# Transformer encoder layer with differential attention, retention heads and squared-ReLU MLP

A Trainium2 kernel in Tile, and a series of changes to it. Each change is traced through the code, then its result is given.

The kernel runs one encoder layer over 2048 rows of 1024 features in five phases, each with its own SBUF and PSUM pools, and passes most data between phases through DRAM scratch tiles. The first phase normalises and transposes `x` into `hTh` and `hTl` and multiplies by seven 512-column blocks of `w_in`; the next two compute retention and differential attention, and the last two apply `w_out` and the MLP with residuals. Most matrix products split each fp32 operand into a high and a low `F32R` part and add three matmuls in PSUM through `mm3`. ScalarE does the table functions and many PSUM copies, VectorE the arithmetic and reductions, GpSimd elementwise work on SBUF, and the sync queue the DMAs. The tile framework records every overlapping read and write of a tile and places the semaphores; each tag of a pool owns a fixed number of slots.

## The inputs

The reference program's inputs, by name, type and shape:

~~~text
x: float32 [1, 2048, 1024]
norm1_g: float32 [1, 1024]
w_in: float32 [1, 1024, 3584]
q_norm_g: float32 [1, 64]
k_norm_g: float32 [1, 64]
lambda_q1: float32 [1, 4, 64]
lambda_k1: float32 [1, 4, 64]
lambda_q2: float32 [1, 4, 64]
lambda_k2: float32 [1, 4, 64]
diff_out_g: float32 [1, 512]
ret_decay_fwd: float32 [1, 8]
ret_decay_bwd: float32 [1, 8]
ret_gn_g: float32 [1, 512]
w_out: float32 [1, 1024, 1024]
norm2_g: float32 [1, 1024]
w_mlp1: float32 [1, 1024, 4096]
w_mlp2: float32 [1, 4096, 1024]
~~~

## The kernel

This version passes the check below.

~~~python
from contextlib import ExitStack
import concourse.bass as bass
import concourse.tile as tile
from concourse import mybir
from concourse._compat import with_exitstack
from concourse.masks import make_identity
F32 = mybir.dt.float32
F32R = mybir.dt.float32r
F16 = mybir.dt.float16
AF = mybir.ActivationFunctionType
ALU = mybir.AluOpType
AX = mybir.AxisListType
PSUM = bass.MemoryType.PSUM
DRAM = bass.MemoryType.DRAM
P = 128
S = 2048
DM = 1024
KT = DM // P
NT = S // P
NG = S // 512
DFF = 4096
DH = 4
RH = 8
C = 128
EPS = 1e-6
LAM_INIT = 0.2
SLOPES = [2.0 ** (-8.0 * (h + 1) / DH) for h in range(DH)]
def mm3(nc, out, ah, al, bh, bl, first, last):
    nc.tensor.matmul(out, ah, bh, start=first, stop=False)
    nc.tensor.matmul(out, ah, bl, start=False, stop=False)
    nc.tensor.matmul(out, al, bh, start=False, stop=last)
def split_sbuf(nc, hi, lo, src, eng_hi, eng_lo):
    if eng_hi == "act":
        nc.scalar.activation(hi, src, AF.Copy)
    elif eng_hi == "pool":
        nc.gpsimd.tensor_scalar(hi, src, 1.0, 1.0, op0=ALU.mult, op1=ALU.mult)
    else:
        nc.vector.tensor_copy(hi, src)
    e = nc.gpsimd if eng_lo == "pool" else nc.vector
    e.tensor_tensor(out=lo, in0=src, in1=hi.bitcast(F32), op=ALU.subtract)
def split_psum(nc, hi, lo, src, scale=None):
    if scale is None:
        nc.scalar.activation(hi, src, AF.Copy)
        nc.vector.tensor_tensor(out=lo, in0=src, in1=hi.bitcast(F32), op=ALU.subtract)
    else:
        nc.scalar.activation(hi, src, AF.Copy, scale=scale)
        nc.vector.scalar_tensor_tensor(
            out=lo, in0=src, scalar=scale, in1=hi.bitcast(F32), op0=ALU.mult, op1=ALU.subtract
        )
def rsqrt_mean(nc, pool, st, n, eps_t, w):
    v = pool.tile([P, w], F32, tag="rsv", name="rsv")
    t = pool.tile([P, w], F32, tag="rst", name="rst")
    nc.vector.tensor_scalar(v[:], st, 1.0 / n, EPS, op0=ALU.mult, op1=ALU.add)
    nc.scalar.activation(st, st, AF.Sqrt, bias=eps_t[:], scale=1.0 / n)
    nc.vector.reciprocal(st, st)
    nc.vector.scalar_tensor_tensor(out=t[:], in0=v[:], scalar=-0.5, in1=st, op0=ALU.mult, op1=ALU.mult)
    nc.vector.tensor_tensor(out=t[:], in0=t[:], in1=st, op=ALU.mult)
    nc.vector.scalar_tensor_tensor(out=st, in0=t[:], scalar=1.5, in1=st, op0=ALU.add, op1=ALU.mult)
@with_exitstack
def encoder(ctx: ExitStack, tc: tile.TileContext, a: dict, out: bass.AP, dbg=None):
    nc = tc.nc
    x, w_in, w_out, w1, w2 = a["x"], a["w_in"], a["w_out"], a["w_mlp1"], a["w_mlp2"]
    x = x.rearrange("b s d -> (b s) d")
    out = out.rearrange("b s d -> (b s) d")
    w_in, w_out, w1, w2 = (w.rearrange("l k n -> (l k) n") for w in (w_in, w_out, w1, w2))
    cp = ctx.enter_context(tc.tile_pool(name="const", bufs=1))
    dr = ctx.enter_context(tc.tile_pool(name="scratch", bufs=1, space=DRAM))
    def const(shape, name, dt=F32):
        return cp.tile(shape, dt, tag=name, name=name)
    def scratch(shape, name, dt=F32):
        return dr.tile(shape, dt, tag=name, name=name)
    qh_d, ql_d, kh_d, kl_d = (
        [scratch([P, S], f"{n}{h}", F32R) for h in range(DH)] for n in ("qhd", "qld", "khd", "kld")
    )
    vh_d, vl_d = (scratch([S, 512], n, F32R) for n in ("vhd", "vld"))
    rq_d, rk_d = ([scratch([P, S], f"{n}{p}") for p in range(4)] for n in ("rqd", "rkd"))
    rv_d, gate_d = (scratch([S, 512], n) for n in ("rvd", "gated"))
    at_d = [scratch([S, P], f"atd{h}") for h in range(DH)]
    y_d = [scratch([S, P], f"yd{p}") for p in range(4)]
    x1_d = scratch([S, DM], "x1d")
    kstack = ExitStack()
    kp = kstack.enter_context(tc.tile_pool(name="ktmp", bufs=1))
    ident = const([P, P], "ident")
    make_identity(nc, ident[:])
    eps_t = const([P, 1], "eps")
    nc.vector.memset(eps_t[:], EPS)
    g1 = const([P, KT], "g1")
    g2 = const([P, KT], "g2")
    with nc.allow_non_contiguous_dma(reason="small vectors"):
        nc.sync.dma_start(g1[:], a["norm1_g"].rearrange("l (k p) -> p (l k)", p=P))
        nc.sync.dma_start(g2[:], a["norm2_g"].rearrange("l (k p) -> p (l k)", p=P))
        qg = const([P, 1], "qg")
        kg = const([P, 1], "kg")
        for c in range(2):
            for t, s in ((qg, a["q_norm_g"]), (kg, a["k_norm_g"])):
                nc.sync.dma_start(t[c * 64 : (c + 1) * 64, :], s.rearrange("l d -> d l"))
        dog = const([P, 512], "dog")
        nc.sync.dma_start(dog[:], a["diff_out_g"].to_broadcast([P, 512]))
        gng = const([P, 512], "gng")
        nc.sync.dma_start(gng[:], a["ret_gn_g"].to_broadcast([P, 512]))
        dec = const([P, 24], "dec")
        df, db = a["ret_decay_fwd"], a["ret_decay_bwd"]
        nc.sync.dma_start(dec[:, 0:8], df.to_broadcast([P, 8]))
        nc.sync.dma_start(dec[:, 8:16], db.to_broadcast([P, 8]))
        for half in range(2):
            rows = slice(half * 64, half * 64 + 64)
            for j, s in ((16, df), (20, db)):
                sel = s.rearrange("l (p two) -> l p two", two=2)[:, :, half]
                nc.sync.dma_start(dec[rows, j : j + 4], sel.to_broadcast([64, 4]))
        lv = kp.tile([P, 4, 256], F32, tag="lv", name="lv")
        for i, n in enumerate(("lambda_q1", "lambda_k1", "lambda_q2", "lambda_k2")):
            src = a[n].rearrange("l h d -> l (h d)")
            nc.sync.dma_start(lv[:, i, :], src.to_broadcast([P, 256]))
    nc.vector.tensor_scalar(qg[:], qg[:], -0.125, None, op0=ALU.mult)
    nc.vector.tensor_scalar(dog[:], dog[:], 1.0 - LAM_INIT, None, op0=ALU.mult)
    nlam = const([P, DH], "nlam")
    lp = kp.tile([P, 2, DH, 64], F32, tag="lp", name="lp")
    ls = const([P, 2, DH], "ls")
    for i in range(2):
        nc.vector.tensor_tensor(
            out=lp[:, i].rearrange("p h d -> p (h d)"), in0=lv[:, 2 * i], in1=lv[:, 2 * i + 1], op=ALU.mult
        )
    nc.vector.tensor_reduce(out=ls[:], in_=lp[:], axis=AX.X, op=ALU.add)
    nc.scalar.activation(ls[:], ls[:], AF.Exp)
    nc.vector.tensor_tensor(out=nlam[:], in0=ls[:, 1], in1=ls[:, 0], op=ALU.subtract)
    nc.vector.tensor_scalar(nlam[:], nlam[:], -LAM_INIT, None, op0=ALU.add)
    lg = const([P, 24], "lg")
    t0, t1, t2 = (const([P, 24], f"lgt{i}") for i in range(3))
    nc.vector.tensor_scalar(t0[:], dec[:], -1.0, None, op0=ALU.mult)
    nc.vector.tensor_tensor(out=t0[:], in0=t0[:], in1=dec[:], op=ALU.min)
    nc.scalar.activation(t0[:], t0[:], AF.Exp)
    nc.vector.tensor_scalar(t1[:], t0[:], 2.0, None, op0=ALU.add)
    nc.vector.reciprocal(t1[:], t1[:])
    nc.vector.tensor_tensor(out=t0[:], in0=t0[:], in1=t1[:], op=ALU.mult)
    nc.vector.tensor_tensor(out=t1[:], in0=t0[:], in1=t0[:], op=ALU.mult)
    nc.vector.tensor_scalar(t2[:], t1[:], 1.0 / 17, 1.0 / 15, op0=ALU.mult, op1=ALU.add)
    for k in (13, 11, 9, 7, 5, 3, 1):
        nc.vector.tensor_tensor(out=t2[:], in0=t2[:], in1=t1[:], op=ALU.mult)
        nc.vector.tensor_scalar(t2[:], t2[:], 1.0 / k, None, op0=ALU.add)
    nc.vector.tensor_tensor(out=t2[:], in0=t2[:], in1=t0[:], op=ALU.mult)
    nc.vector.tensor_scalar(t0[:], dec[:], 0.0, None, op0=ALU.min)
    nc.vector.scalar_tensor_tensor(
        out=lg[:], in0=t2[:], scalar=-2.0, in1=t0[:], op0=ALU.mult, op1=ALU.add
    )
    col = const([P, P], "col")
    nc.gpsimd.iota(col[:], pattern=[[1, P]], base=0, channel_multiplier=0, allow_small_or_imprecise_dtypes=True)
    prow = const([P, 1], "prow")
    nc.gpsimd.iota(prow[:], pattern=[[0, 1]], base=0, channel_multiplier=1, allow_small_or_imprecise_dtypes=True)
    rel = const([P, P], "rel")
    nc.vector.tensor_scalar(rel[:], col[:], prow[:], None, op0=ALU.subtract)
    relf = const([P, P], "relf")
    relb = const([P, P], "relb")
    nc.vector.tensor_scalar(relf[:], rel[:], 0.0, None, op0=ALU.max)
    nc.vector.tensor_scalar(relb[:], rel[:], -1.0, 0.0, op0=ALU.mult, op1=ALU.max)
    wpos = const([P, 2], "wpos")
    nc.vector.tensor_scalar(wpos[:, 0:1], prow[:], -1.0, C - 1.0, op0=ALU.mult, op1=ALU.add)
    nc.vector.tensor_copy(wpos[:, 1:2], prow[:])
    wf = const([P, RH], "wf")
    wb = const([P, RH], "wb")
    nc.vector.tensor_scalar(wf[:], lg[:, 0:8], wpos[:, 0:1], None, op0=ALU.mult)
    nc.vector.tensor_scalar(wb[:], lg[:, 8:16], wpos[:, 1:2], None, op0=ALU.mult)
    nc.scalar.activation(wf[:], wf[:], AF.Exp)
    nc.scalar.activation(wb[:], wb[:], AF.Exp)
    gch = const([P, 8], "gch")
    nc.scalar.activation(gch[:], lg[:, 16:24], AF.Exp, scale=float(C))
    bmask = const([P, P], "bmask")
    nc.gpsimd.memset(bmask[:], 0.0)
    nc.gpsimd.memset(bmask[0:64, 0:64], 1.0)
    nc.gpsimd.memset(bmask[64:128, 64:128], 1.0)
    kstack.close()
    with ExitStack() as ph:
        hp = ph.enter_context(tc.tile_pool(name="hT", bufs=1))
        wp = ph.enter_context(tc.tile_pool(name="wst", bufs=4))
        wr = ph.enter_context(tc.tile_pool(name="wring", bufs=5))
        tp = ph.enter_context(tc.tile_pool(name="tmp1", bufs=2))
        pt = ph.enter_context(tc.tile_pool(name="ps_t1", bufs=3, space=PSUM))
        pm = ph.enter_context(tc.tile_pool(name="ps_m1", bufs=5, space=PSUM))
        hTh = [hp.tile([P, KT, 512], F32R, tag=f"hTh{g}", name=f"hTh{g}") for g in range(NG)]
        hTl = [hp.tile([P, KT, 512], F32R, tag=f"hTl{g}", name=f"hTl{g}") for g in range(NG)]
        ss = cp.tile([P, NT], F32, tag="ss1", name="ss1")
        for g in range(NG):
            xts = []
            for t in range(4):
                tt = g * 4 + t
                xt = wp.tile([P, DM], F32, tag="wst", name="xt")
                nc.sync.dma_start(xt[:], x[tt * P : (tt + 1) * P, :])
                sq = tp.tile([P, DM], F16, tag="ev", name="sq", bufs=2)
                nc.scalar.activation(sq[:], xt[:], AF.Square, accum_out=ss[:, tt : tt + 1])
                xts.append(xt)
            sl = ss[:, g * 4 : g * 4 + 4]
            rsqrt_mean(nc, tp, sl, DM, eps_t, 4)
            for t in range(4):
                nc.vector.tensor_scalar(xts[t][:], xts[t][:], ss[:, g * 4 + t : g * 4 + t + 1], None, op0=ALU.mult)
            for k in range(KT):
                ps = pt.tile([P, 512], F32, tag="pt", name="pt")
                for t in range(4):
                    nc.tensor.transpose(ps[:, t * P : (t + 1) * P], xts[t][:, k * P : (k + 1) * P], ident[:])
                split_psum(nc, hTh[g][:, k], hTl[g][:, k], ps[:], g1[:, k : k + 1])
        blocks = [("rq", 3), ("rk", 4), ("rv", 5), ("rg", 6), ("q", 0), ("k", 1), ("v", 2)]
        for what, blk in blocks:
            wh, wl = [], []
            for k0 in range(0, KT, 2):
                th = wr.tile([P, 2, 512], F32R, tag="wh", name="wh")
                tl = wr.tile([P, 2, 512], F32R, tag="wl", name="wl")
                st = wp.tile([P, 2, 512], F32, tag="wst", name="wst")
                nc.sync.dma_start(
                    st[:],
                    w_in[k0 * P : (k0 + 2) * P, blk * 512 : (blk + 1) * 512].rearrange("(k p) n -> p k n", p=P),
                )
                split_sbuf(nc, th[:], tl[:], st[:], "pool", "dve")
                wh += [th[:, i] for i in range(2)]
                wl += [tl[:, i] for i in range(2)]
            if what in ("rq", "rk"):
                dst = rq_d if what == "rq" else rk_d
                for ft in range(4):
                    fs = slice(ft * P, (ft + 1) * P)
                    for g in range(NG):
                        ps = pm.tile([P, 512], F32, tag="pm", name="pm")
                        for k in range(KT):
                            mm3(nc, ps[:], wh[k][:, fs], wl[k][:, fs], hTh[g][:, k], hTl[g][:, k], k == 0, k == KT - 1)
                        ev = tp.tile([P, 512], F32, tag="ev", name="ev", bufs=2)
                        nc.scalar.activation(ev[:], ps[:], AF.Copy, scale=1.0 if what == "rq" else 0.125)
                        nc.sync.dma_start(dst[ft][:, g * 512 : (g + 1) * 512], ev[:])
                continue
            for tt in range(NT):
                g, ts = tt // 4, slice(tt % 4 * P, tt % 4 * P + P)
                rows = slice(tt * P, (tt + 1) * P)
                ps = pm.tile([P, 512], F32, tag="pm", name="pm")
                for k in range(KT):
                    mm3(nc, ps[:], hTh[g][:, k, ts], hTl[g][:, k, ts], wh[k], wl[k], k == 0, k == KT - 1)
                if what == "rv":
                    ev = tp.tile([P, 512], F32, tag="ev", name="ev", bufs=2)
                    nc.scalar.activation(ev[:], ps[:], AF.Copy)
                    nc.sync.dma_start(rv_d[rows, :], ev[:])
                elif what == "rg":
                    sg = tp.tile([P, 512], F32, tag="sg", name="sg")
                    ev = tp.tile([P, 512], F32, tag="ev", name="ev", bufs=2)
                    nc.scalar.activation(sg[:], ps[:], AF.Sigmoid)
                    nc.vector.tensor_tensor(out=sg[:], in0=ps[:], in1=sg[:], op=ALU.mult)
                    nc.gpsimd.tensor_tensor(out=ev[:], in0=sg[:], in1=gng[:], op=ALU.mult)
                    nc.sync.dma_start(gate_d[rows, :], ev[:])
                elif what == "v":
                    hi = tp.tile([P, 512], F32R, tag="hi", name="hi", bufs=1)
                    lo = tp.tile([P, 512], F32R, tag="lo", name="lo", bufs=1)
                    split_psum(nc, hi[:], lo[:], ps[:])
                    nc.sync.dma_start(vh_d[rows, :].bitcast(F32), hi[:].bitcast(F32))
                    nc.sync.dma_start(vl_d[rows, :].bitcast(F32), lo[:].bitcast(F32))
                else:
                    sg = tp.tile([P, 512], F32, tag="sg", name="sg")
                    st8 = tp.tile([P, 8], F32, tag="st8", name="st8")
                    nc.scalar.activation(sg[:], ps[:], AF.Square)
                    nc.vector.tensor_reduce(
                        out=st8[:], in_=sg[:].rearrange("p (c d) -> p c d", d=64), axis=AX.X, op=ALU.add
                    )
                    rsqrt_mean(nc, tp, st8[:], 64, eps_t, 8)
                    qn = tp.tile([P, 512], F32, tag="sg", name="qn")
                    nc.vector.tensor_tensor(
                        out=qn[:].rearrange("p (c d) -> p c d", d=64),
                        in0=ps[:].rearrange("p (c d) -> p c d", d=64),
                        in1=st8[:].unsqueeze(2).to_broadcast([P, 8, 64]),
                        op=ALU.mult,
                    )
                    pq = pt.tile([P, 512], F32, tag="pt", name="pt")
                    for h in range(4):
                        nc.tensor.transpose(pq[:, h * P : (h + 1) * P], qn[:, h * P : (h + 1) * P], ident[:])
                    hi = tp.tile([P, 512], F32R, tag="hi", name="hi", bufs=1)
                    lo = tp.tile([P, 512], F32R, tag="lo", name="lo", bufs=1)
                    split_psum(nc, hi[:], lo[:], pq[:], (qg if what == "q" else kg)[:])
                    dh, dl = (qh_d, ql_d) if what == "q" else (kh_d, kl_d)
                    for h in range(4):
                        nc.sync.dma_start(dh[h][:, rows].bitcast(F32), hi[:, h * P : (h + 1) * P].bitcast(F32))
                        nc.sync.dma_start(dl[h][:, rows].bitcast(F32), lo[:, h * P : (h + 1) * P].bitcast(F32))
    with ExitStack() as ph:
        bp = ph.enter_context(tc.tile_pool(name="ret1", bufs=1))
        rp = ph.enter_context(tc.tile_pool(name="ret2", bufs=2))
        pr_t = ph.enter_context(tc.tile_pool(name="ps_rt", bufs=2, space=PSUM))
        pr_k = ph.enter_context(tc.tile_pool(name="ps_rk", bufs=2, space=PSUM))
        pr_s = ph.enter_context(tc.tile_pool(name="ps_rs", bufs=2, space=PSUM))
        pr_y = ph.enter_context(tc.tile_pool(name="ps_ry", bufs=2, space=PSUM))
        qds = [bp.tile([P, NT, 2, C], F32, tag=f"qd{i}", name=f"qd{i}") for i in range(2)]
        for qd in qds:
            nc.gpsimd.memset(qd[0:64, :, 1, :], 0.0)
            nc.gpsimd.memset(qd[64:128, :, 0, :], 0.0)
        for pr in range(4):
            qd = qds[pr % 2]
            kT = rp.tile([P, S], F32, tag="kT", name="kT")
            qT = rp.tile([P, S], F32, tag="qT", name="qT")
            v = rp.tile([P, NT, P], F32, tag="rv", name="rv")
            nc.sync.dma_start(kT[:], rk_d[pr][:, :])
            nc.sync.dma_start(v[:], rv_d[:, pr * P : (pr + 1) * P].rearrange("(t p) d -> p t d", p=P))
            nc.sync.dma_start(qT[:], rq_d[pr][:, :])
            for half in range(2):
                rs = slice(half * 64, half * 64 + 64)
                nc.sync.dma_start(qd[rs, :, half, :], rq_d[pr][rs, :].rearrange("p (t c) -> p t c", c=C))
            dm = rp.tile([P, 2, C], F32, tag="dm", name="dm", bufs=1)
            qw = rp.tile([P, 2, C], F32, tag="qw", name="qw", bufs=1)
            tmp = rp.tile([P, C], F32, tag="dmt", name="dmt", bufs=1)
            for j in range(2):
                h = 2 * pr + j
                nc.vector.tensor_scalar(tmp[:], relf[:], lg[:, h : h + 1], None, op0=ALU.mult)
                nc.vector.scalar_tensor_tensor(
                    out=dm[:, j], in0=relb[:], scalar=lg[:, 8 + h : 9 + h], in1=tmp[:], op0=ALU.mult, op1=ALU.add
                )
            nc.scalar.activation(dm[:], dm[:], AF.Exp)
            nc.vector.tensor_scalar(qw[:, 0], col[:], 1.0, lg[:, 16 + pr : 17 + pr], op0=ALU.add, op1=ALU.mult)
            nc.vector.tensor_scalar(tmp[:], col[:], -1.0, float(C), op0=ALU.mult, op1=ALU.add)
            nc.vector.tensor_scalar(qw[:, 1], tmp[:], lg[:, 20 + pr : 21 + pr], None, op0=ALU.mult)
            nc.scalar.activation(qw[:], qw[:], AF.Exp)
            kvs = [bp.tile([P, NT, P], F32, tag=f"kv{d}", name=f"kv{d}") for d in range(2)]
            for n4 in range(4):
                ps = pr_t.tile([P, 4, 2, 64], F32, tag="rt", name="rt")
                for i in range(4):
                    n = n4 * 4 + i
                    nc.tensor.transpose(ps[:, i].rearrange("p a b -> p (a b)"), kT[:, n * C : (n + 1) * C], ident[:])
                for d in range(2):
                    kw = rp.tile([P, 4, 2, 64], F32, tag="kw", name="kw", bufs=3)
                    w = (wf, wb)[d]
                    if d == 0:
                        nc.vector.tensor_tensor(
                            out=kw[:],
                            in0=ps[:],
                            in1=w[:, 2 * pr : 2 * pr + 2].unsqueeze(1).unsqueeze(3).to_broadcast([P, 4, 2, 64]),
                            op=ALU.mult,
                        )
                    else:
                        for j in range(2):
                            nc.scalar.activation(
                                kw[:, :, j, :], ps[:, :, j, :], AF.Copy, scale=w[:, 2 * pr + j : 2 * pr + j + 1]
                            )
                    pk = pr_k.tile([P, 4, P], F32, tag="rkv", name="rkv")
                    for i in range(4):
                        n = n4 * 4 + i
                        nc.tensor.matmul(
                            pk[:, i], kw[:, i].rearrange("p a b -> p (a b)"), v[:, n], start=True, stop=True
                        )
                    nc.vector.tensor_tensor(
                        out=kvs[d][:, n4 * 4 : n4 * 4 + 4],
                        in0=pk[:],
                        in1=bmask[:].unsqueeze(1).to_broadcast([P, 4, P]),
                        op=ALU.mult,
                    )
            for n in range(1, NT):
                nc.vector.scalar_tensor_tensor(
                    out=kvs[0][:, n], in0=kvs[0][:, n - 1], scalar=gch[:, pr : pr + 1], in1=kvs[0][:, n],
                    op0=ALU.mult, op1=ALU.add,
                )
                m = NT - 1 - n
                nc.vector.scalar_tensor_tensor(
                    out=kvs[1][:, m], in0=kvs[1][:, m + 1], scalar=gch[:, 4 + pr : 5 + pr], in1=kvs[1][:, m],
                    op0=ALU.mult, op1=ALU.add,
                )
            qf = [rp.tile([P, NT, C], F32, tag=f"qf{d}", name=f"qf{d}", bufs=1) for d in range(2)]
            for d in range(2):
                nc.gpsimd.tensor_tensor(
                    out=qf[d][:],
                    in0=qT[:].rearrange("p (t c) -> p t c", c=C),
                    in1=qw[:, d].unsqueeze(1).to_broadcast([P, NT, C]),
                    op=ALU.mult,
                )
            for n4 in range(4):
                py = pr_y.tile([P, 4, C], F32, tag="ry", name="ry")
                for i in range(4):
                    n = n4 * 4 + i
                    pS = pr_s.tile([P, 2, C], F32, tag="rS", name="rS")
                    nc.tensor.matmul(pS[:], kT[:, n * C : (n + 1) * C], qd[:, n], start=True, stop=True)
                    sd = rp.tile([P, 2, C], F32, tag="sd", name="sd", bufs=3)
                    nc.vector.tensor_tensor(out=sd[:], in0=pS[:], in1=dm[:], op=ALU.mult)
                    first = True
                    for d, m in ((0, n - 1), (1, n + 1)):
                        if 0 <= m < NT:
                            nc.tensor.matmul(
                                py[:, i], kvs[d][:, m], qf[d][:, n], start=first, stop=False, skip_group_check=True
                            )
                            first = False
                    for j in range(2):
                        nc.tensor.matmul(
                            py[j * 64 : (j + 1) * 64, i], v[:, n, j * 64 : (j + 1) * 64], sd[:, j],
                            start=False, stop=True, skip_group_check=True,
                        )
                yT = rp.tile([P, 4, C], F32, tag="yT", name="yT")
                nc.scalar.activation(yT[:], py[:], AF.Copy)
                pz = pr_t.tile([P, 4, P], F32, tag="rt", name="rt")
                for i in range(4):
                    nc.tensor.transpose(pz[:, i], yT[:, i], ident[:])
                yt = rp.tile([P, 4, P], F32, tag="yt", name="yt")
                nc.scalar.activation(yt[:], pz[:], AF.Copy)
                nc.sync.dma_start(y_d[pr][n4 * 512 : (n4 + 1) * 512, :].rearrange("(t p) d -> p t d", p=P), yt[:])
    BW = 2 * S - P
    QG = 256
    with ExitStack() as ph:
        bp = ph.enter_context(tc.tile_pool(name="att1", bufs=1))
        ap2 = ph.enter_context(tc.tile_pool(name="att2", bufs=2))
        sp = ph.enter_context(tc.tile_pool(name="att_s", bufs=2))
        ps_s = ph.enter_context(tc.tile_pool(name="ps_as", bufs=2, space=PSUM))
        ps_t = ph.enter_context(tc.tile_pool(name="ps_at", bufs=2, space=PSUM))
        ps_v = ph.enter_context(tc.tile_pool(name="ps_av", bufs=1, space=PSUM))
        ps_o = ph.enter_context(tc.tile_pool(name="ps_ao", bufs=1, space=PSUM))
        dist = bp.tile([P, BW], F16, tag="dist", name="dist")
        HB = BW // 2
        for i in range(2):
            dtmp = sp.tile([P, HB], F32, tag="p", name="dtmp", bufs=4)
            nc.gpsimd.iota(
                dtmp[:], pattern=[[-1, HB]], base=S - P - i * HB, channel_multiplier=1,
                allow_small_or_imprecise_dtypes=True,
            )
            nc.vector.scalar_tensor_tensor(
                out=dist[:, i * HB : (i + 1) * HB], in0=dtmp[:], scalar=-1.0, in1=dtmp[:], op0=ALU.mult, op1=ALU.max
            )
        for h in range(DH):
            ka = ap2.tile([P, 2, S], F32R, tag="ka", name="ka")
            for c in range(2):
                rs = slice(c * 64, c * 64 + 64)
                nc.sync.dma_start(ka[0:64, c].bitcast(F32), kh_d[h][rs, :].bitcast(F32))
                nc.sync.dma_start(ka[64:128, c].bitcast(F32), kl_d[h][rs, :].bitcast(F32))
            vh = ap2.tile([P, NT, P], F32R, tag="vh", name="vh")
            vl = ap2.tile([P, NT, P], F32R, tag="vl", name="vl")
            for t, s in ((vh, vh_d), (vl, vl_d)):
                nc.sync.dma_start(
                    t[:].bitcast(F32), s[:, h * P : (h + 1) * P].rearrange("(t p) d -> p t d", p=P).bitcast(F32)
                )
            bias = ap2.tile([P, BW], F16, tag="bias", name="bias", bufs=1)
            nc.vector.tensor_scalar(bias[:], dist[:], SLOPES[h], None, op0=ALU.mult)
            for qg_i in range(S // QG):
                qs = slice(qg_i * QG, (qg_i + 1) * QG)
                qa = ap2.tile([P, 2, QG], F32R, tag="qa", name="qa")
                qb = ap2.tile([P, 2, QG], F32R, tag="qb", name="qb")
                for t, s in ((qa, qh_d), (qb, ql_d)):
                    for half in range(2):
                        nc.sync.dma_start(
                            t[half * 64 : half * 64 + 64].bitcast(F32),
                            s[h][:, qs].rearrange("(c d) q -> d c q", d=64).bitcast(F32),
                        )
                aTh = ap2.tile([P, NT, QG], F32R, tag="aTh", name="aTh")
                aTl = ap2.tile([P, NT, QG], F32R, tag="aTl", name="aTl")
                rl = ap2.tile([P, QG // P], F32, tag="rl", name="rl")
                for qi in range(QG // P):
                    qt = qg_i * (QG // P) + qi
                    ps_, ls_ = [], []
                    for c in range(2):
                        p = sp.tile([P, S], F32, tag="p", name="p", bufs=4)
                        nm = sp.tile([P, 2], F32, tag="nm", name="nm", bufs=4)
                        for hf in range(2):
                            sc = ps_s.tile([P, 1024], F32, tag="sc", name="sc")
                            for kb in range(2):
                                o = sc[:, kb * 512 : (kb + 1) * 512]
                                r = ka[:, c, hf * 1024 + kb * 512 : hf * 1024 + (kb + 1) * 512]
                                ql = slice(qi * P, qi * P + P)
                                nc.tensor.matmul(o, qa[:, c, ql], r, start=True, stop=False)
                                nc.tensor.matmul(o, qb[:, c, ql], r, start=False, stop=True)
                            b0 = hf * 1024 + S - P - qt * P
                            nc.vector.tensor_tensor_reduce(
                                out=p[:, hf * 1024 : (hf + 1) * 1024],
                                in0=sc[:],
                                in1=bias[:, b0 : b0 + 1024],
                                scale=1.0,
                                scalar=3.0e38 if hf == 0 else nm[:, 0:1],
                                op0=ALU.add,
                                op1=ALU.min,
                                accum_out=nm[:, hf : hf + 1],
                            )
                        l = sp.tile([P, 1], F32, tag="l", name="l", bufs=6)
                        nc.scalar.activation(p[:], p[:], AF.Exp, bias=nm[:, 1:2], scale=-1.0, accum_out=l[:])
                        ps_.append(p)
                        ls_.append(l)
                    ratio = sp.tile([P, 1], F32, tag="ratio", name="ratio", bufs=4)
                    nc.vector.reciprocal(ratio[:], ls_[1][:])
                    nc.vector.tensor_scalar(
                        ratio[:], ratio[:], ls_[0][:], nlam[:, h : h + 1], op0=ALU.mult, op1=ALU.mult
                    )
                    nc.vector.reciprocal(rl[:, qi : qi + 1], ls_[0][:])
                    nc.gpsimd.tensor_scalar(ps_[1][:], ps_[1][:], ratio[:], 1.0, op0=ALU.mult, op1=ALU.mult)
                    nc.gpsimd.tensor_tensor(out=ps_[0][:], in0=ps_[0][:], in1=ps_[1][:], op=ALU.add)
                    for k4 in range(4):
                        pa = ps_t.tile([P, 4, P], F32, tag="pa", name="pa")
                        for i in range(4):
                            kt = k4 * 4 + i
                            nc.tensor.transpose(pa[:, i], ps_[0][:, kt * P : (kt + 1) * P], ident[:])
                        ks, qq = slice(k4 * 4, k4 * 4 + 4), slice(qi * P, qi * P + P)
                        split_psum(nc, aTh[:, ks, qq], aTl[:, ks, qq], pa[:])
                po = ps_v.tile([P, QG], F32, tag="po", name="po")
                for kt in range(NT):
                    mm3(nc, po[:], vh[:, kt], vl[:, kt], aTh[:, kt], aTl[:, kt], kt == 0, kt == NT - 1)
                oT = ap2.tile([P, QG], F32, tag="oT", name="oT")
                nc.scalar.activation(oT[:], po[:], AF.Copy)
                pz = ps_o.tile([P, QG // P, P], F32, tag="pz", name="pz")
                for qi in range(QG // P):
                    nc.tensor.transpose(pz[:, qi], oT[:, qi * P : (qi + 1) * P], ident[:])
                ot = ap2.tile([P, QG // P, P], F32, tag="ot", name="ot")
                for qi in range(QG // P):
                    nc.scalar.activation(ot[:, qi], pz[:, qi], AF.Copy, scale=rl[:, qi : qi + 1])
                nc.sync.dma_start(at_d[h][qs, :].rearrange("(t p) d -> p t d", p=P), ot[:])
    rs2 = cp.tile([P, NT], F32, tag="rs2", name="rs2")
    with ExitStack() as ph:
        wop = ph.enter_context(tc.tile_pool(name="wo", bufs=1))
        tp = ph.enter_context(tc.tile_pool(name="mix", bufs=2))
        pt = ph.enter_context(tc.tile_pool(name="ps_mt", bufs=4, space=PSUM))
        pm = ph.enter_context(tc.tile_pool(name="ps_mm", bufs=4, space=PSUM))
        woh = wop.tile([P, KT, DM], F32R, tag="woh", name="woh")
        wol = wop.tile([P, KT, DM], F32R, tag="wol", name="wol")
        for k in range(KT):
            st = tp.tile([P, DM], F32, tag="wos", name="wos", bufs=3)
            nc.sync.dma_start(st[:], w_out[k * P : (k + 1) * P, :])
            split_sbuf(nc, woh[:, k], wol[:, k], st[:], "pool", "dve")
        for tt in range(NT):
            rows = slice(tt * P, (tt + 1) * P)
            mx = tp.tile([P, DM], F32, tag="mx", name="mx")
            xt = tp.tile([P, DM], F32, tag="xt2", name="xt2")
            gt = tp.tile([P, 512], F32, tag="gt", name="gt")
            for h in range(4):
                nc.sync.dma_start(mx[:, h * P : (h + 1) * P], at_d[h][rows, :])
                nc.sync.dma_start(mx[:, 512 + h * P : 512 + (h + 1) * P], y_d[h][rows, :])
            nc.sync.dma_start(gt[:], gate_d[rows, :])
            nc.sync.dma_start(xt[:], x[rows, :])
            sq = tp.tile([P, 512], F32, tag="msq", name="msq")
            st = tp.tile([P, 12], F32, tag="mst", name="mst")
            mu = tp.tile([P, 8], F32, tag="mmu", name="mmu")
            at3 = mx[:, 0:512].rearrange("p (h d) -> p h d", d=P)
            y3 = mx[:, 512:1024].rearrange("p (h d) -> p h d", d=64)
            sqa = sq[:].rearrange("p (h d) -> p h d", d=P)
            sqy = sq[:].rearrange("p (h d) -> p h d", d=64)
            nc.scalar.activation(sq[:], mx[:, 0:512], AF.Square)
            nc.vector.tensor_reduce(out=st[:, 0:4], in_=sqa, axis=AX.X, op=ALU.add)
            nc.vector.tensor_scalar(st[:, 0:4], st[:, 0:4], 0.5, None, op0=ALU.mult)
            nc.vector.tensor_reduce(out=mu[:], in_=y3, axis=AX.X, op=ALU.add)
            nc.vector.tensor_scalar(mu[:], mu[:], 1.0 / 64, None, op0=ALU.mult)
            nc.vector.tensor_tensor(out=y3, in0=y3, in1=mu[:].unsqueeze(2).to_broadcast([P, 8, 64]), op=ALU.subtract)
            sq2 = tp.tile([P, 512], F32, tag="msq", name="msq")
            nc.scalar.activation(sq2[:], mx[:, 512:1024], AF.Square)
            nc.vector.tensor_reduce(
                out=st[:, 4:12], in_=sq2[:].rearrange("p (h d) -> p h d", d=64), axis=AX.X, op=ALU.add
            )
            rsqrt_mean(nc, tp, st[:], 64, eps_t, 12)
            nc.vector.tensor_tensor(
                out=at3, in0=at3, in1=st[:, 0:4].unsqueeze(2).to_broadcast([P, 4, P]), op=ALU.mult
            )
            nc.vector.tensor_tensor(out=y3, in0=y3, in1=st[:, 4:12].unsqueeze(2).to_broadcast([P, 8, 64]), op=ALU.mult)
            nc.gpsimd.tensor_tensor(out=mx[:, 0:512], in0=mx[:, 0:512], in1=dog[:], op=ALU.mult)
            nc.gpsimd.tensor_tensor(out=mx[:, 512:1024], in0=mx[:, 512:1024], in1=gt[:], op=ALU.mult)
            mTh = tp.tile([P, KT, P], F32R, tag="mTh", name="mTh")
            mTl = tp.tile([P, KT, P], F32R, tag="mTl", name="mTl")
            for k4 in range(2):
                ps = pt.tile([P, 4, P], F32, tag="mt", name="mt")
                for i in range(4):
                    k = k4 * 4 + i
                    nc.tensor.transpose(ps[:, i], mx[:, k * P : (k + 1) * P], ident[:])
                split_psum(nc, mTh[:, k4 * 4 : k4 * 4 + 4], mTl[:, k4 * 4 : k4 * 4 + 4], ps[:])
            for nh in range(2):
                ns = slice(nh * 512, (nh + 1) * 512)
                ps = pm.tile([P, 512], F32, tag="mm", name="mm")
                for k in range(KT):
                    mm3(nc, ps[:], mTh[:, k], mTl[:, k], woh[:, k, ns], wol[:, k, ns], k == 0, k == KT - 1)
                nc.vector.tensor_tensor(out=xt[:, ns], in0=ps[:], in1=xt[:, ns], op=ALU.add)
            sqx = tp.tile([P, DM], F32, tag="sqx", name="sqx", bufs=1)
            nc.scalar.activation(sqx[:], xt[:], AF.Square, accum_out=rs2[:, tt : tt + 1])
            nc.sync.dma_start(x1_d[rows, :], xt[:])
        rsqrt_mean(nc, tp, rs2[:], DM, eps_t, NT)
    G = 1024
    GT = G // P
    FC = 2
    with ExitStack() as ph:
        hp = ph.enter_context(tc.tile_pool(name="h2T", bufs=1))
        wp = ph.enter_context(tc.tile_pool(name="mw", bufs=3))
        up = ph.enter_context(tc.tile_pool(name="mu", bufs=2))
        pt = ph.enter_context(tc.tile_pool(name="ps_ht", bufs=2, space=PSUM))
        p1 = ph.enter_context(tc.tile_pool(name="ps_u", bufs=3, space=PSUM))
        p2 = ph.enter_context(tc.tile_pool(name="ps_o", bufs=3, space=PSUM))
        for g in range(S // G):
            acc = [hp.tile([P, DM], F32, tag=f"acc{t}", name=f"acc{t}") for t in range(GT)]
            h2h = [hp.tile([P, KT, 512], F32R, tag=f"h2h{t}", name=f"h2h{t}") for t in range(2)]
            h2l = [hp.tile([P, KT, 512], F32R, tag=f"h2l{t}", name=f"h2l{t}") for t in range(2)]
            for hg in range(2):
                hts = []
                for t in range(4):
                    t8 = hg * 4 + t
                    tt = g * GT + t8
                    nc.sync.dma_start(acc[t8][:], x1_d[tt * P : (tt + 1) * P, :])
                    ht = wp.tile([P, DM], F32, tag="st", name="ht", bufs=4)
                    nc.vector.tensor_scalar(ht[:], acc[t8][:], rs2[:, tt : tt + 1], None, op0=ALU.mult)
                    hts.append(ht)
                for k in range(KT):
                    ps = pt.tile([P, 512], F32, tag="ht", name="htp")
                    for t in range(4):
                        nc.tensor.transpose(ps[:, t * P : (t + 1) * P], hts[t][:, k * P : (k + 1) * P], ident[:])
                    split_psum(nc, h2h[hg][:, k], h2l[hg][:, k], ps[:], g2[:, k : k + 1])
            for fc in range(DFF // P // FC):
                us, w2s = [], []
                for f in range(FC):
                    ft = fc * FC + f
                    s1 = wp.tile([P, KT, P], F32, tag="st", name="s1", bufs=4)
                    nc.sync.dma_start(s1[:], w1[:, ft * P : (ft + 1) * P].rearrange("(k p) n -> p k n", p=P))
                    w1h = wp.tile([P, KT, P], F32R, tag="w1h", name="w1h", bufs=2)
                    w1l = wp.tile([P, KT, P], F32R, tag="w1l", name="w1l", bufs=2)
                    split_sbuf(nc, w1h[:], w1l[:], s1[:], "act", "dve")
                    s2 = wp.tile([P, DM], F32, tag="st", name="s2", bufs=4)
                    nc.sync.dma_start(s2[:], w2[ft * P : (ft + 1) * P, :])
                    w2h = wp.tile([P, DM], F32R, tag="w2h", name="w2h")
                    w2l = wp.tile([P, DM], F32R, tag="w2l", name="w2l")
                    split_sbuf(nc, w2h[:], w2l[:], s2[:], "act", "pool")
                    uh = up.tile([P, G], F32R, tag=f"uh{f}", name=f"uh{f}")
                    ul = up.tile([P, G], F32R, tag=f"ul{f}", name=f"ul{f}")
                    for hg in range(2):
                        ps = p1.tile([P, 512], F32, tag="pu", name="pu")
                        for k in range(KT):
                            mm3(nc, ps[:], w1h[:, k], w1l[:, k], h2h[hg][:, k], h2l[hg][:, k], k == 0, k == KT - 1)
                        r = up.tile([P, 512], F32, tag="r", name="r")
                        nc.scalar.activation(r[:], ps[:], AF.Relu)
                        u2 = up.tile([P, 512], F32, tag="u2", name="u2")
                        nc.gpsimd.tensor_tensor(out=u2[:], in0=r[:], in1=r[:], op=ALU.mult)
                        hs = slice(hg * 512, (hg + 1) * 512)
                        split_sbuf(nc, uh[:, hs], ul[:, hs], u2[:], "act", "pool")
                    us.append((uh, ul))
                    w2s.append((w2h, w2l))
                for t8 in range(GT):
                    ts = slice(t8 * P, (t8 + 1) * P)
                    for nh in range(2):
                        ns = slice(nh * 512, (nh + 1) * 512)
                        ps = p2.tile([P, 512], F32, tag="po2", name="po2")
                        for f in range(FC):
                            (uh, ul), (w2h, w2l) = us[f], w2s[f]
                            mm3(nc, ps[:], uh[:, ts], ul[:, ts], w2h[:, ns], w2l[:, ns], f == 0, f == FC - 1)
                        nc.vector.tensor_tensor(out=acc[t8][:, ns], in0=ps[:], in1=acc[t8][:, ns], op=ALU.add)
            for t8 in range(GT):
                tt = g * GT + t8
                nc.sync.dma_start(out[tt * P : (tt + 1) * P, :], acc[t8][:])
_INS = [
    "x", "norm1_g", "w_in", "q_norm_g", "k_norm_g", "lambda_q1", "lambda_k1", "lambda_q2", "lambda_k2",
    "diff_out_g", "ret_decay_fwd", "ret_decay_bwd", "ret_gn_g", "w_out", "norm2_g", "w_mlp1", "w_mlp2",
]
def kernel(**inputs):
    import numpy as _np
    import concourse.bacc as _bacc
    from concourse.bass_utils import run_bass_kernel_spmd as _run
    nc = _bacc.Bacc("TRN2", target_bir_lowering=False, num_devices=1)
    arrays, args = {}, {}
    for name in _INS:
        v = _np.ascontiguousarray(inputs[name])
        arrays[f"in_{name}"] = v
        args[name] = nc.dram_tensor(f"in_{name}", v.shape, mybir.dt.from_np(v.dtype), kind="ExternalInput").ap()
    out = nc.dram_tensor("out_0", (1, S, DM), F32, kind="ExternalOutput").ap()
    with tile.TileContext(nc) as tc:
        encoder(tc, args, out)
    r = _run(nc, [arrays], core_ids=[0])
    return r.results[0]["out_0"]
~~~

## The check

Each version is built for the chip and then run in the instruction-level simulator with its race detector on. The run must end, and the outputs must be finite and agree with the reference within bounds. A version can fail by a data race (a PSUM bank conflict among them), a semaphore race, a deadlock, NaN or inf, wrong values, a read of memory that it has not written, or a refusal by the build. The simulator fills memory that was never written with NaN and refuses most reads of bytes that still belong to an earlier tile. Tile gives a tile its slot at its first write; tiles of one tag take their slots in the order in which the code first writes them, while other ready work may be reordered; a deadlock over slots is found when the kernel is built.

## Change 1, to the kernel above

~~~diff
--- before.py
+++ after.py
@@ -188,7 +188,8 @@
                 nc.scalar.activation(sq[:], xt[:], AF.Square, accum_out=ss[:, tt : tt + 1])
                 xts.append(xt)
             sl = ss[:, g * 4 : g * 4 + 4]
-            rsqrt_mean(nc, tp, sl, DM, eps_t, 4)
+            nc.scalar.activation(sl, sl, AF.Sqrt, bias=eps_t[:], scale=1.0 / DM)
+            nc.vector.reciprocal(sl, sl)
             for t in range(4):
                 nc.vector.tensor_scalar(xts[t][:], xts[t][:], ss[:, g * 4 + t : g * 4 + t + 1], None, op0=ALU.mult)
             for k in range(KT):
@@ -252,7 +253,8 @@
                     nc.vector.tensor_reduce(
                         out=st8[:], in_=sg[:].rearrange("p (c d) -> p c d", d=64), axis=AX.X, op=ALU.add
                     )
-                    rsqrt_mean(nc, tp, st8[:], 64, eps_t, 8)
+                    nc.scalar.activation(st8[:], st8[:], AF.Sqrt, bias=eps_t[:], scale=1.0 / 64)
+                    nc.vector.reciprocal(st8[:], st8[:])
                     qn = tp.tile([P, 512], F32, tag="sg", name="qn")
                     nc.vector.tensor_tensor(
                         out=qn[:].rearrange("p (c d) -> p c d", d=64),
@@ -529,7 +531,8 @@
             nc.vector.tensor_reduce(
                 out=st[:, 4:12], in_=sq2[:].rearrange("p (h d) -> p h d", d=64), axis=AX.X, op=ALU.add
             )
-            rsqrt_mean(nc, tp, st[:], 64, eps_t, 12)
+            nc.scalar.activation(st[:], st[:], AF.Sqrt, bias=eps_t[:], scale=1.0 / 64)
+            nc.vector.reciprocal(st[:], st[:])
             nc.vector.tensor_tensor(
                 out=at3, in0=at3, in1=st[:, 0:4].unsqueeze(2).to_broadcast([P, 4, P]), op=ALU.mult
             )
@@ -553,7 +556,8 @@
             sqx = tp.tile([P, DM], F32, tag="sqx", name="sqx", bufs=1)
             nc.scalar.activation(sqx[:], xt[:], AF.Square, accum_out=rs2[:, tt : tt + 1])
             nc.sync.dma_start(x1_d[rows, :], xt[:])
-        rsqrt_mean(nc, tp, rs2[:], DM, eps_t, NT)
+        nc.scalar.activation(rs2[:], rs2[:], AF.Sqrt, bias=eps_t[:], scale=1.0 / DM)
+        nc.vector.reciprocal(rs2[:], rs2[:])
     G = 1024
     GT = G // P
     FC = 2
~~~

The change replaces all four calls of `rsqrt_mean` with an in-place `AF.Sqrt` activation followed by `nc.vector.reciprocal`, so the Newton step no longer runs. Two things are to be checked: whether each in-place pair on `sl`, `st8`, `st` and `rs2` is ordered after the sums and before the scaling that reads it, and whether the unrefined `AF.Sqrt` result keeps the outputs within bounds.

`sl` gets four columns from `accum_out=ss[:, tt : tt + 1]` on ScalarE, `st8` and `st` get theirs from `tensor_reduce` on VectorE, and `rs2` collects sixteen columns over the `tt` loop. Each `AF.Sqrt` names the same range as input and output, `nc.vector.reciprocal` names it again, and the multiplies into `xts`, `qn`, `at3`, `y3` and `ht` read it. The accesses overlap in one tile, so the framework orders each read after its write. `rs2` lies in `cp`, which stays open into the last phase. Each pair runs between sums and scaling.

The scales are `1.0 / DM` and `1.0 / 64`, and the attention columns of `st` were halved first, which gives 1/128. The bias `eps_t` is 1e-6, so no root falls below 1e-3 and every reciprocal is finite. The Trainium skill, page "ScalarE: Activation LUTs", measures sqrt at 58 ULP at most over [1, 2), about 7e-6 relative, and exp at 165 ULP. The page gives no measured figure for sqrt outside that range; with that figure taken as typical, each norm factor is finer than the unrefined `AF.Exp` of the softmax, and the squared ReLU only doubles the relative error of `rs2`, so the outputs hold.

Verdict: it passes the check.

Result: the version passed the check.

## Change 2, to the kernel above

~~~diff
--- before.py
+++ after.py
@@ -188,7 +188,8 @@
                 nc.scalar.activation(sq[:], xt[:], AF.Square, accum_out=ss[:, tt : tt + 1])
                 xts.append(xt)
             sl = ss[:, g * 4 : g * 4 + 4]
-            rsqrt_mean(nc, tp, sl, DM, eps_t, 4)
+            nc.scalar.activation(sl, sl, AF.Sqrt, bias=eps_t[:], scale=1.0 / DM)
+            nc.vector.reciprocal(sl, sl)
             for t in range(4):
                 nc.vector.tensor_scalar(xts[t][:], xts[t][:], ss[:, g * 4 + t : g * 4 + t + 1], None, op0=ALU.mult)
             for k in range(KT):
@@ -199,17 +200,19 @@
         blocks = [("rq", 3), ("rk", 4), ("rv", 5), ("rg", 6), ("q", 0), ("k", 1), ("v", 2)]
         for what, blk in blocks:
             wh, wl = [], []
-            for k0 in range(0, KT, 2):
-                th = wr.tile([P, 2, 512], F32R, tag="wh", name="wh")
-                tl = wr.tile([P, 2, 512], F32R, tag="wl", name="wl")
-                st = wp.tile([P, 2, 512], F32, tag="wst", name="wst")
-                nc.sync.dma_start(
-                    st[:],
-                    w_in[k0 * P : (k0 + 2) * P, blk * 512 : (blk + 1) * 512].rearrange("(k p) n -> p k n", p=P),
-                )
-                split_sbuf(nc, th[:], tl[:], st[:], "pool", "dve")
-                wh += [th[:, i] for i in range(2)]
-                wl += [tl[:, i] for i in range(2)]
+            for hb in range(2):
+                th = wr.tile([P, 4, 512], F32R, tag="wh", name="wh")
+                tl = wr.tile([P, 4, 512], F32R, tag="wl", name="wl")
+                for kk in range(2):
+                    k0 = hb * 4 + kk * 2
+                    st = wp.tile([P, 2, 512], F32, tag="wst", name="wst")
+                    nc.sync.dma_start(
+                        st[:],
+                        w_in[k0 * P : (k0 + 2) * P, blk * 512 : (blk + 1) * 512].rearrange("(k p) n -> p k n", p=P),
+                    )
+                    split_sbuf(nc, th[:, kk * 2 : kk * 2 + 2], tl[:, kk * 2 : kk * 2 + 2], st[:], "pool", "dve")
+                wh += [th[:, i] for i in range(4)]
+                wl += [tl[:, i] for i in range(4)]
             if what in ("rq", "rk"):
                 dst = rq_d if what == "rq" else rk_d
                 for ft in range(4):
~~~

The change takes the first norm's scale from `AF.Sqrt` and `reciprocal` alone, and loads each `w_in` block into two four-row `wh` and `wl` tiles instead of four two-row ones. Two things are to be checked: whether five slots each of the larger `wh` and `wl` fit in SBUF beside `hTh`, `hTl` and the other pools, and whether `wh[k]` and `wl[k]` still hold row block `k`.

Each `th` and `tl` is now `[P, 4, 512]` in `F32R`, which is 4 × 512 × 4 = 8192 bytes per partition. The pool `wr` has `bufs=5`, and tags `wh` and `wl` own five slots each, so it needs 2 × 5 × 8 KiB = 80 KiB. Already open are `hp` with eight tiles of 8 × 512 × 4 bytes, 128 KiB in all, and `wp` with four 4 KiB `wst` slots, 16 KiB. The Trainium skill, page "SBUF — State Buffer", leaves 208 KiB per partition usable on trn2. After 144 KiB only 64 KiB remains, and the tables in `cp` take about 8 KiB of that. The pool `wring` has no place, and it is met before `tmp1`, which is opened after it.

The indices are right. `k0 = hb * 4 + kk * 2` loads blocks `k0` and `k0 + 1` into `th[:, kk * 2 : kk * 2 + 2]`, and each `hb` appends `th[:, 0]` to `th[:, 3]`, so `wh[k]` and `wl[k]` hold block `k`. The build stops at the allocation all the same.

Verdict: the build refuses it.

Result: the version was refused by the build.

~~~text
ValueError: Not enough space for pool "wring" with 80 kb per partition, max_allocated=0 in MemoryType.SB. There was 55.875 kb per partition left
  Pool allocated at kernel.py:174
  line 644, in kernel: encoder(tc, args, out)
~~~

## Change 3, to the kernel above

~~~diff
--- before.py
+++ after.py
@@ -188,7 +188,8 @@
                 nc.scalar.activation(sq[:], xt[:], AF.Square, accum_out=ss[:, tt : tt + 1])
                 xts.append(xt)
             sl = ss[:, g * 4 : g * 4 + 4]
-            rsqrt_mean(nc, tp, sl, DM, eps_t, 4)
+            nc.scalar.activation(sl, sl, AF.Sqrt, bias=eps_t[:], scale=1.0 / DM)
+            nc.vector.reciprocal(sl, sl)
             for t in range(4):
                 nc.vector.tensor_scalar(xts[t][:], xts[t][:], ss[:, g * 4 + t : g * 4 + t + 1], None, op0=ALU.mult)
             for k in range(KT):
~~~

The change replaces the `rsqrt_mean` call on `sl` in the first norm with an in-place `AF.Sqrt` activation and a `reciprocal`; the other three calls stay. Two things are to be checked: whether `xts` scaled by the unrefined `ss` columns keeps the outputs within bounds, and whether all four `accum_out` columns of `sl` are complete before the in-place `AF.Sqrt` reads them.

One factor per row multiplies all 1024 elements of `xts[t]`, and its error is that of the ScalarE square root, measured at 58 ULP at most over [1, 2), about 7e-6 relative. It reaches `hTh` and `hTl` only as a common scale of a row. In q and k the `rsqrt_mean` call on `st8` divides it out again. In `v`, `rv`, `rq` and `rk` it passes through linearly, and in the gate through a smooth sigmoid. The unrefined `AF.Exp` of the softmax carries 165 ULP, a larger error, so the outputs stay within bounds.

Group `g` writes `ss` columns `g * 4` to `g * 4 + 3` with four `AF.Square` activations, and `sl` spans exactly those four. `AF.Sqrt` runs on the same engine, and the Trainium skill, page "VectorE: DVE Perf Modes", shows a ScalarE accumulator output read stale when no semaphore intervenes. Each column overlaps `sl`, so the framework records four read-after-write edges and `AF.Sqrt` waits for all of them. `reciprocal` then waits for `AF.Sqrt`, and the four `tensor_scalar` lines wait for `reciprocal`.

Verdict: it passes the check.

Result: the version passed the check.

## Change 4, to the kernel above

~~~diff
--- before.py
+++ after.py
@@ -252,8 +252,9 @@
                     nc.vector.tensor_reduce(
                         out=st8[:], in_=sg[:].rearrange("p (c d) -> p c d", d=64), axis=AX.X, op=ALU.add
                     )
-                    rsqrt_mean(nc, tp, st8[:], 64, eps_t, 8)
-                    qn = tp.tile([P, 512], F32, tag="sg", name="qn")
+                    nc.scalar.activation(st8[:], st8[:], AF.Sqrt, bias=eps_t[:], scale=1.0 / 64)
+                    nc.vector.reciprocal(st8[:], st8[:])
+                    qn = tp.tile([P, 512], F32, tag="qn", name="qn")
                     nc.vector.tensor_tensor(
                         out=qn[:].rearrange("p (c d) -> p c d", d=64),
                         in0=ps[:].rearrange("p (c d) -> p c d", d=64),
~~~

The change replaces the `rsqrt_mean` call on `st8` with `AF.Sqrt` and `reciprocal`, and moves `qn` from tag `sg` to a tag of its own. Two things are to be checked: whether `st8` without the Newton step is accurate enough for the normalised q and k, and whether the added `qn` slots in `tp` fit in SBUF beside the phase's other pools and `cp`.

`st8` holds eight sums of 64 squares per row, and the two new lines form the reciprocal of the root of sum/64 + 1e-6. The ScalarE root measures 58 ULP at most over [1, 2), about 7e-6, below the 165 ULP of the `AF.Exp` in the softmax. Accuracy holds.

SBUF offers 224 − 16, about 208 KiB, per partition. `hT` takes 8 × 16 = 128 KiB, `wst` 4 × 4 = 16 KiB and `wring` 2 × 5 × 4 = 40 KiB, which leaves about 24,400 bytes for `cp` and `tmp1`. Tiles are padded to 32 bytes per partition. In `cp`, `dog` and `gng` take 4096, six 128-column tables 3072, five 24-column tables 480, `ss1` and `rs2` 128, and twelve small tiles 384: 8160 bytes.

In `tmp1`, tags `ev`, `sg` and now `qn` have two 2048-byte slots each, 12288; `hi` and `lo` add 4096; `st8`, and `rsv` and `rst` from the first norm's remaining call, add 192. That is 16576 bytes. The two pools need 24736, more than the about 24,400 left, so `tmp1`, opened last in SBUF, cannot be placed.

Verdict: the build refuses it.

Result: the version was refused by the build.

~~~text
ValueError: Not enough space for pool "tmp1" with 16.1875 kb per partition, max_allocated=0 in MemoryType.SB. There was 15.875 kb per partition left
  Pool allocated at kernel.py:175
  line 642, in kernel: encoder(tc, args, out)
~~~

## Change 5, to the kernel above

~~~diff
--- before.py
+++ after.py
@@ -252,7 +252,8 @@
                     nc.vector.tensor_reduce(
                         out=st8[:], in_=sg[:].rearrange("p (c d) -> p c d", d=64), axis=AX.X, op=ALU.add
                     )
-                    rsqrt_mean(nc, tp, st8[:], 64, eps_t, 8)
+                    nc.scalar.activation(st8[:], st8[:], AF.Sqrt, bias=eps_t[:], scale=1.0 / 64)
+                    nc.vector.reciprocal(st8[:], st8[:])
                     qn = tp.tile([P, 512], F32, tag="sg", name="qn")
                     nc.vector.tensor_tensor(
                         out=qn[:].rearrange("p (c d) -> p c d", d=64),
~~~

The change replaces the `rsqrt_mean` call on `st8` in the q and k branch with an in-place `AF.Sqrt` activation and a `reciprocal`. Two things are to be checked: whether `st8` computed without the Newton step keeps q, k and the attention outputs within bounds, and whether `tensor_reduce`, `AF.Sqrt`, `reciprocal` and the multiply into `qn` touch `st8` in that order.

Each of the eight `st8` values scales 64 elements of one row of q or k. The ScalarE root measures 58 ULP at most over [1, 2), about 7e-6 relative, and the reciprocal keeps that relative error. A score is a product of one q and one k factor, so it moves by at most about 1.4e-5 of itself. With gains near 1 a score is at most about 8 in size (64 × 0.125), so a softmax weight moves by about 1e-4 of itself at most, and `v` is untouched. The `AF.Exp` on those scores carries up to 165 ULP, about 2e-5, and runs unrefined. The bias `eps_t` of 1e-6 keeps the root at 1e-3 or above, so the reciprocal is finite. The attention outputs stay within bounds.

`tensor_reduce` on VectorE writes `st8`; `AF.Sqrt` on ScalarE reads and rewrites it; `nc.vector.reciprocal` does the same on VectorE; the multiply into `qn` reads it through `st8[:].unsqueeze(2)`. All four name the same bytes of one tile, so the framework places a wait at each of the three read-after-write edges, across engines and within VectorE. Tag `st8` has two slots with one tile per `tt`, and a slot is reused only after the multiply that reads it, so the order holds.

Verdict: it passes the check.

Result: the version passed the check.
